# A change to a kernel

A Trainium2 kernel in raw Bass. Each change is traced through the code before it is run; then its result is given, and at the end why.

## The inputs

From the reference program:

~~~python
D_MODEL = 1024
BATCH = 1
SEQ = 2048
DEPTH = 1
F32 = jnp.float32
EPS = 1e-6
N_MEM = 256
D_MIX = D_MODEL
D_A = D_MIX // 4
D_B = D_MIX // 4
D_C = D_MIX // 4
D_D = D_MIX - D_A - D_B - D_C
HG_HEADS = 4
HG_DK = D_A // HG_HEADS
HG_DV = D_A // HG_HEADS
HG_CHUNK = 64
LRU_BLOCKS = 4
LRU_BW = D_B // LRU_BLOCKS
LRU_CONV = 4
LRU_C = 8.0
S5_GROUP = 16
S5_GROUPS = D_C // S5_GROUP
S5_STATE = 64
RW_HEADS = 4
RW_HD = D_D // RW_HEADS
RW_DECAY_LORA = 32
RW_A_LORA = 32
RW_G_LORA = 64
RW_LN_EPS = 64e-5
P_D = 3 * D_D + RW_DECAY_LORA + RW_A_LORA + RW_G_LORA
XA_HEADS = 4
XA_HD = D_MODEL // XA_HEADS
D_FF = 2816
FFN_CONV = 3
IN_SIZES = (D_A, D_A, D_A, D_A, D_B, D_B, D_C, P_D)
P_IN = sum(IN_SIZES)
IN_SPLITS = tuple(int(v) for v in np.cumsum(IN_SIZES)[:-1])
RW_SPLITS = tuple(int(v) for v in np.cumsum((D_D, D_D, D_D, RW_DECAY_LORA, RW_A_LORA, RW_G_LORA))[:-1])
kernel_name = 'hymba_style_hgrn2_rglru_s5_rwkv7_hybrid'
~~~

The reference program's inputs, by name, type and shape:

~~~text
x: float32 [1, 2048, 1024]
mem: float32 [1, 256, 1024]
lb_param: float32 [1, 256]
mix_norm: float32 [1, 1024]
w_in: float32 [1, 1024, 2688]
w_out: float32 [1, 1024, 1024]
hg_norm: float32 [1, 256]
lru_conv_w: float32 [1, 4, 256]
lru_conv_b: float32 [1, 256]
lru_wa: float32 [1, 4, 64, 64]
lru_ba: float32 [1, 4, 64]
lru_wx: float32 [1, 4, 64, 64]
lru_bx: float32 [1, 4, 64]
lru_lam: float32 [1, 4, 64]
lru_norm: float32 [1, 256]
s5_a_re: float32 [1, 16, 64]
s5_a_im: float32 [1, 16, 64]
s5_log_dt: float32 [1, 16]
s5_b_re: float32 [1, 16, 64, 16]
s5_b_im: float32 [1, 16, 64, 16]
s5_c_re: float32 [1, 16, 16, 64]
s5_c_im: float32 [1, 16, 16, 64]
s5_d: float32 [1, 256]
s5_w_glu: float32 [1, 256, 256]
s5_b_glu: float32 [1, 256]
s5_norm: float32 [1, 256]
rw_mu: float32 [1, 896]
rw_w0: float32 [1, 256]
rw_w_up: float32 [1, 32, 256]
rw_a0: float32 [1, 256]
rw_a_up: float32 [1, 32, 256]
rw_g_up: float32 [1, 64, 256]
rw_k_k: float32 [1, 256]
rw_k_a: float32 [1, 256]
rw_r_k: float32 [1, 4, 64]
rw_ln_g: float32 [1, 256]
rw_ln_b: float32 [1, 256]
xa_norm: float32 [1, 1024]
xa_mem_norm: float32 [1, 1024]
xa_wq: float32 [1, 1024, 1024]
xa_wkv: float32 [1, 1024, 2048]
xa_wo: float32 [1, 1024, 1024]
ffn_norm: float32 [1, 1024]
ffn_w_up: float32 [1, 1024, 5632]
ffn_conv_w: float32 [1, 3, 5632]
ffn_conv_b: float32 [1, 5632]
ffn_w_down: float32 [1, 2816, 1024]
final_norm: float32 [1024]
~~~

## The kernel

This version passes the check below. Parts that the changes do not touch are left out, as marked.

~~~python
from contextlib import ExitStack
import concourse.bass as bass
import numpy as np
from concourse import mybir
F32 = mybir.dt.float32
F32R = mybir.dt.float32r
I32 = mybir.dt.int32
ALU = mybir.AluOpType
ACT = mybir.ActivationFunctionType
AX_X = mybir.AxisListType.X
P = 128
SEQ, D_MODEL, N_MEM = 2048, 1024, 256
KT = D_MODEL // P
G2 = 2
TB = 512
NB = SEQ // TB
TC = 128
# ... lines 18 to 23 left out
HD = 64
# ... lines 25 to 34 left out
SCAN = ("q", "k", "cum", "r", "kp", "kk", "b", "csig")
LATE = ("ag", "dg", "bonus", "yb", "yc")
class Signal:
    def __init__(self, sem, n=1, unit=1, seed=0):
        self.sem, self.n, self.unit, self.seed = sem, n, unit, seed
    def at(self, p, k=None, back=0):
        k = self.n if k is None else k + 1
        return self.sem, p * (self.n * self.unit) + ((self.seed - back) * self.n + k) * self.unit
# ... lines 43 to 45 left out
    def __init__(self, engine, sem, p=0, n=0):
        self.engine, self.sem, self.p, self.n, self.k = engine, sem, p, n, 0
    def done(self, instruction, signal=None, k=0):
        if signal is None:
            instruction.then_inc(self.sem, 1)
            self.k += 1
            self.engine.wait_ge(self.sem, self.p * self.n + self.k)
        else:
            instruction.then_inc(signal.sem, 1)
            self.engine.wait_ge(*signal.at(self.p, k))
    def check(self):
        assert self.k == self.n, f"{self.k} instructions of its own in a pass, {self.n} were said"
def load_constants(nc, ctx, mixers, D):
    def sb(name, shape, dt=F32):
        return ctx.enter_context(nc.sbuf_tensor(name, shape, dt))
# ... lines 61 to 69 left out
    C = {"prm": prm, "ident": cst[:, 0:P], "headones": cst[:, P:2 * P], "ones": cst[:, 2 * P:3 * P], "reset": cst[:, 3 * P:],
         "pair_mask": masks[:, 0:2 * P].rearrange("p (m n) -> p m n", m=2),
         "level_mask": masks[:, 2 * P:].rearrange("p (m n) -> p m n", n=HD),
         "lora": lora, "lru_w": lru_w, "loaded": sem("constants_loaded"), "loaded_n": 5 * 16,
# ... lines 74 to 85 left out
    with nc.Block() as block:
        @block.sync
        def _(sp):
            for dst, src in ((prm[:], D["prm"]), (cst[:], D["cst"]), (masks[:], D["masks"]), (lora[:], D["lora"]),
                             (lru_w[:], D["lru_w"])):
                sp.dma_start(dst, src).then_inc(C["loaded"], 16)
        @block.scalar
        def _(act):
            own = Own(act, own_a)
            act.wait_ge(C["loaded"], C["loaded_n"])
            own.done(act.activation(d[5], cols("lru_lam", G2), ACT.Abs))
            own.done(act.activation(d[5], d[5], ACT.Exp, scale=-1.0))
            own.done(act.activation(d[5], d[5], ACT.Ln, bias=1.0))
        @block.vector
        def _(dve):
            own = Own(dve, own_v)
            dve.wait_ge(C["loaded"], C["loaded_n"])
# ... lines 103 to 114 left out
def project_and_prepare(nc, ctx, D, C):
    with ExitStack() as mem:
        def sb(name, shape, dt=F32):
            return mem.enter_context(nc.sbuf_tensor(name, shape, dt))
# ... lines 119 to 135 left out
        T["cum"], T["h"] = T["e"], T["gi"]
# ... lines 137 to 145 left out
        col, ident, headones, ones = C["col"], C["ident"], C["headones"], C["ones"]
# ... lines 147 to 236 left out
        def _(pe):
            for s in (proj_done, vaux_done):
                s.seed_by(pe)
            pe.wait_ge(C["loaded"], C["loaded_n"])
            def turn_block(p):
                pe.wait_ge(*xn_ready.at(p))
                for k in range(KT):
                    if k >= 2:
                        pe.wait_ge(*hn_ready.at(p, k - 2))
                    for j in range(CB):
                        mm = pe.transpose(turn[:, k % 2, j * P:(j + 1) * P], x_t[:, j, k * P:(k + 1) * P], ident)
                    mm.then_inc(turned.sem, 1)
            def run(p, has_next):
# ... lines 250 to 254 left out
                def small_products(n):
# ... lines 256 to 273 left out
                    if n in (16, 17):
                        t = n - 16
                        dve_bank_free(4 + t)
                        for j in range(CB):
                            mm = pe.transpose(aux_v[:, j * P:(j + 1) * P], z[:, 5 + t, 1 + j * P:1 + (j + 1) * P], ident)
                        mm.then_inc(vaux_done.sem, 1)
                def with_tokens_across(m):
                    pe.wait_ge(*proj_out.at(p, TOK + m))
                    pe.wait_ge(*aux_out.at(p, 10 + m - 2))
                    for j in range(CB):
                        mm = pe.transpose(aux_a[:, m % 2, j * P:(j + 1) * P], late_tile(m)[:, j * P:(j + 1) * P], ident)
# ... lines 285 to 310 left out
        def _(act):
# ... lines 312 to 328 left out
            def run(p, has_next):
# ... lines 330 to 379 left out
                own.done(act.activation(T["e"][:], T["e"][:], ACT.Exp, scale=-1.0))
                act.wait_ge(*f_clamped.at(p))
                own.done(act.activation(T["ag"][:], T["ag"][:], ACT.Exp, scale=-1.0))
                for t in range(G2):
                    act.wait_ge(*csig_done.at(p, t))
                    act.activation(T["decay"][:, t], T["gr"][:, t], ACT.Exp, scale=C["log_a"][:, t:t + 1]).then_inc(a_ready.sem, 1)
# ... lines 386 to 421 left out
        def _(dve):
# ... lines 423 to 446 left out
            def run(p, has_next):
# ... lines 448 to 505 left out
                for t in range(G2):
                    own.done(dve.tensor_tensor_scan(T["cum"][:, t], chunk_start, T["e"][:, t], 0.0, ALU.mult, ALU.add))
# ... lines 508 to 532 left out
                dve.wait_ge(*b_root.at(p))
                own.done(dve.reciprocal(T["inv"][:, 0], T["inv"][:, 0]))
                for t in range(G2):
                    own.done(dve.scalar_tensor_tensor(T["h"][:, t], T["h"][:, t], col("lru_norm", t), T["inv"][:, 0],
                                                      ALU.mult, ALU.mult), *((dve_end,) if t else ()))
                own.check()
            mean_square(0)
            scale_block(0)
            gained(0)
            blocks(nc.vector.Fori, run)
def scan_chunks(nc, ctx, D, C):
    with ExitStack() as mem:
        def sb(name, shape, dt=F32):
            return mem.enter_context(nc.sbuf_tensor(name, shape, dt))
        def bank(name, shape):
            return mem.enter_context(nc.psum_tensor(name, shape, F32))
        def sig(name, n=1, unit=1, seed=0):
            return Signal(nc.alloc_semaphore(name), n, unit, seed)
        H = G2 * 2
        NL = len(LEVELS)
        NI = NL - 2
        MID = TC // 2 - 1
        feats = [sb(f"feats{u}", [P, len(SCAN) - 1, G2, TC]) for u in range(2)]
        cs = [sb(f"cs{u}", [P, G2, 1 + TC]) for u in range(2)]
        va = [sb(f"va{u}", [P, G2 * P]) for u in range(2)]
        vd = [sb(f"vd{u}", [P, G2 * P]) for u in range(2)]
        halves = [sb(f"halves{u}", [P, NL, G2, TC]) for u in range(2)]
        e_from = [sb(f"e_from{u}", [P, G2, 1 + TC]) for u in range(2)]
        e_to = [sb(f"e_to{u}", [P, G2, TC]) for u in range(2)]
        kr = [sb(f"kr{u}", [P, G2, 2, TC]) for u in range(2)]
# ... lines 563 to 569 stand in the diff
        scores_a = [sb(f"scores_a{u}", [P, H, TC]) for u in range(2)]
        low = sb("low", [P, H, HD])
        corner_d = [sb(f"corner_d{u}", [P, H, HD]) for u in range(2)]
        first = sb("first_off", [P, H, HD])
        off = sb("off", [P, NI, H, HD])
        inv_start = sb("inv_start", [P, H, HD])
        invs = sb("invs", [P, 2, H, HD])
        w = sb("w", [P, H, HD])
        corner_y = sb("corner_y", [P, H, HD])
        inv = [sb(f"inv{u}", [P, H, TC]) for u in range(2)]
        bk_tok = [sb(f"bk_tok{u}", [P, 2, G2, TC]) for u in range(2)]
        kc_tok = [sb(f"kc_tok{u}", [P, G2, TC]) for u in range(2)]
        rhs = sb("rhs", [P, H, HD])
        sa = sb("sa", [P, H, HD])
        state_a = [sb(f"state_a{u}", [P, G2, HD]) for u in range(2)]
        state_d = [sb(f"state_d{u}", [P, G2, HD]) for u in range(2)]
        grown_a = sb("grown_a", [P, G2, HD])
        grown_d = sb("grown_d", [P, G2, HD])
        oy = [sb(f"oy{u}", [P, 2, G2, TC]) for u in range(2)]
        ps_t = bank("ps_t", [P, 2, TB])
        ps_k = bank("ps_k", [P, 2, TB])
        ps_g = bank("ps_g", [P, 2, TB])
        ps_q = bank("ps_q", [P, 2, TB])
        ident, level_mask, pair_mask = C["ident"], C["level_mask"], C["pair_mask"]
        eye = level_mask[:, NI + 1:NI + 2]
        Q, K, CUM, R, KP, KK, B = range(len(SCAN) - 1)
        BR, KPK, KPR = range(3)
        loaded = [sig(f"loaded{u}", 2, 16) for u in range(2)]
        v_loaded = [sig(f"v_loaded{u}", 2, 16) for u in range(2)]
        mids, exp_d, kr_ready = (sig(n) for n in ("mids", "exp_d", "kr_ready"))
        exponents, exp_a, halves_ready = sig("exponents", 2), sig("exp_a", 2), sig("halves_ready")
        exp_qk, qk_ready = sig("exp_qk"), sig("qk_ready")
        t_done, low_out, corner_out = sig("t_done"), sig("low_out"), sig("corner_out")
        first_inv, off_ready = sig("first_inv"), sig("off_ready", NI)
        kinds_done, kinds_out = sig("kinds_done", 2), sig("kinds_out", 3)
# ... lines 605 to 608 left out
        turned_k, tok_out = sig("turned_k"), sig("tok_out", 1, 1, 1)
        pairs_a, scored_a, raw_used = sig("pairs_a", 2), sig("scored_a", 2), sig("raw_used")
        diag_out = sig("diag_out", 1, 1, 1)
# ... lines 612 to 624 left out
        def heads(mask, n):
            return mask.broadcast_to([P, H, n])
# ... lines 627 to 631 left out
        def _(sp):
            for s in stored:
                s.seed_by(sp)
            def load(p, u):
                at = bass.ds(p, 1)
                for dst, src in ((feats[u][:], D["scan"][at, :, 0:len(SCAN) - 1]), (cs[u][:, :, 1:], D["scan"][at, :, len(SCAN) - 1])):
                    names = " ".join("bcd"[:len(src.shape) - 2])
                    sp.dma_start(dst, src.rearrange(f"a p {names} -> (a p) {names}")).then_inc(loaded[u].sem, 16)
# ... lines 640 to 643 left out
            def run(i, k, u, steps, has_b):
# ... lines 645 to 650 left out
                if has_b:
# ... lines 652 to 659 left out
        def _(pool):
# ... lines 661 to 664 left out
            def prepare(p, k, u):
                pool.wait_ge(*loaded[u].at(k))
                q, kk, cum = feats[u][:, Q], feats[u][:, K], feats[u][:, CUM]
                for part in PARTS:
                    for m in part:
                        b = LEVELS[m]
                        (c0, c1), (x0, x1) = sides(cum, b), sides(halves[u][:, m], b)
                        middle = c0[:, :, :, b - 1:b].broadcast_to([P, G2, TC // (2 * b), b])
                        pool.tensor_tensor(x0, middle, c0, ALU.subtract)
                        last = pool.tensor_tensor(x1, c1, middle, ALU.subtract)
                    last.then_inc(exponents.sem, 1)
                for n, part in enumerate(PARTS):
                    pool.wait_ge(*exp_a.at(p, n))
                    for m in part:
                        b = LEVELS[m]
                        (k0, _), (_, q1), (x0, x1) = sides(kk, b), sides(q, b), sides(halves[u][:, m], b)
                        pool.tensor_tensor(x0, x0, k0, ALU.mult)
                        last = pool.tensor_tensor(x1, x1, q1, ALU.mult)
                last.then_inc(halves_ready.sem, 1)
            def run(i, k, u, steps, has_b):
                if steps > 0:
                    n = i + 1
                    pool.wait_ge(*low_out.at(n))
                    pool.wait_ge(*inv_out.at(n - 1)) if has_b else None
                    for m in range(NI):
                        pool.tensor_tensor(off[:, m], low[:], heads(level_mask[:, m + 1:m + 2], HD), ALU.mult).then_inc(off_ready.sem, 1)
                if steps > 1:
                    if has_b:
                        pool.wait_ge(*scored_a.at(i, 1))
                    prepare(i + 2, k + 1, u)
            pool.wait_ge(C["loaded"], C["loaded_n"])
            prepare(0, 0, 0)
            iterations(run)
        @block.scalar
        def _(act):
            act.wait_ge(C["prepared"], 1)
            for s in (cx_out, tok_out, oy_out, diag_out):
# ... lines 702 to 708 stand in the diff
                act.activation(s[:, 3], s[:, 1], ACT.Exp)
                act.activation(s[:, 4], s[:, 2], ACT.Exp, scale=DECAY).then_inc(exp_d.sem, 1)
            def prepare_a(p, u):
                cum = feats[u][:, CUM]
# ... lines 713 to 719 stand in the diff
                act.activation(halves[u][:, at], halves[u][:, at], ACT.Exp).then_inc(exp_a.sem, 1)
            def triangles_out(n, v):
                act.wait_ge(*t_done.at(n))
                act.activation(low[:].rearrange("p (q t) n -> p q (t n)", q=2), ps_t[:, :, 0:G2 * HD], ACT.Copy).then_inc(low_out.sem, 1)
                act.activation(corner_d[v][0:HD].rearrange("p (q t) n -> p q (t n)", q=2), ps_t[0:HD, :, G2 * HD:2 * G2 * HD],
                               ACT.Copy).then_inc(corner_out.sem, 1)
            def run(i, k, u, steps, has_b):
                n, v = i + 1, 1 - u
                has_a, has_prep = steps > 0, steps > 1
                if has_a:
                    act.wait_ge(*x0_done.at(n))
                    act.activation(invs[:].rearrange("p a h n -> p a (h n)"), ps_g[:, :, 2 * P:], ACT.Copy).then_inc(x0_out.sem, 1)
                if has_b:
                    act.wait_ge(*rhs_done.at(i))
                    act.activation(rhs[:].rearrange("p (q t) n -> p q (t n)", q=2), ps_t[:, :, 2 * G2 * HD:3 * G2 * HD], ACT.Copy,
                                   scale=-1.0).then_inc(rhs_ready.sem, 1)
                if has_b:
                    act.wait_ge(*sa_done.at(i))
                    act.activation(sa[:].rearrange("p h n -> p (h n)"), ps_t[:, 1, 0:H * HD], ACT.Copy).then_inc(sa_ready.sem, 1)
                for level in range(NI - 1):
                    if has_a:
                        act.wait_ge(*x_done.at(n, level))
                        act.activation(invs[:].rearrange("p a h n -> p a (h n)"), ps_g[:, :, 2 * P:], ACT.Copy).then_inc(x_out.sem, 1)
                    if level == 0 and has_b:
                        act.wait_ge(*scored_a.at(i, 1))
                        for j in range(2):
                            last = act.activation(scores_a[u][rows(j), :, rows(j)], diag_a[rows(j)], ACT.Copy)
# ... lines 747 to 759 stand in the diff
                if has_a:
                    act.wait_ge(*x_done.at(n, NI - 1))
                    act.activation(invs[0:HD, 0].rearrange("p h n -> p (h n)"), ps_g[0:HD, 0, 2 * P:], ACT.Copy)
                    for j in range(2):
                        last = act.activation(inv[v][rows(j), :, rows(j)], ps_g[rows(j), 1, 2 * P:].rearrange("p (h n) -> p h n", n=HD), ACT.Copy)
                    last.then_inc(inv_out.sem, 1)
                    if has_prep:
                        triangles_out(n + 1, u)
                    act.wait_ge(*turned_k.at(n))
                    act.activation(bk_tok[v][:].rearrange("p a t n -> p (a t n)"), ps_k[:, 0], ACT.Copy)
                    act.activation(kc_tok[v][:].rearrange("p t n -> p (t n)"), ps_k[:, 1, 0:G2 * TC], ACT.Copy).then_inc(tok_out.sem, 1)
                    act.wait_ge(*cx_done.at(n))
                    act.activation(inv[v][0:HD, :, HD:], ps_g[0:HD, 1, 0:2 * P].rearrange("p (h n) -> p h n", n=HD), ACT.Copy, scale=-1.0).then_inc(cx_out.sem, 1)
            act.wait_ge(*loaded[0].at(0))
            prepare_d(0, 0)
            exp_halves(0, 0, 0)
            exp_halves(0, 0, 1)
            prepare_a(0, 0)
            triangles_out(0, 0)
            iterations(run)
        @block.vector
        def _(dve):
            start = Own(dve, own["start"])
            dve.wait_ge(C["prepared"], 1)
            zeros = [x[u][:] for u in range(2) for x in (state_a, state_d, scores_a, scores_d, inv)]
            for x in (*zeros, diag_a[:], cs[0][:, :, 0:1], cs[1][:, :, 0:1]):
                last = dve.memset(x, 0.0)
            start.done(last)
            dve.wait_ge(C["loaded"], C["loaded_n"])
            states.seed_by(dve)
            def hold(sem, value):
# ... lines 791 to 797 stand in the diff
            def prepare_kr(p, u):
                f = feats[u]
                dve.wait_ge(*exp_d.at(p))
                dve.tensor_tensor(kr[u][:, :, 0], f[:, KK], e_from[u][:, :, 0:TC], ALU.mult)
                dve.tensor_tensor(kr[u][:, :, 1], f[:, R], e_from[u][:, :, 1:], ALU.mult)
                dve.tensor_tensor(bk[u][:, 0], f[:, B], e_to[u][:], ALU.mult)
                dve.tensor_tensor(bk[u][:, 1], f[:, KP], e_to[u][:], ALU.mult).then_inc(kr_ready.sem, 1)
            def prepare_qk(p, u):
                f = feats[u]
                dve.wait_ge(*exp_qk.at(p))
                dve.tensor_tensor(qc[u][:], qc[u][:], f[:, Q], ALU.mult)
# ... lines 809 to 816 stand in the diff
                me.done(dve.tensor_tensor(grown_d[:], b[:, 2 * P:3 * P].rearrange("p (t n) -> p t n", t=G2), state_d[u][:], ALU.add))
                dve.tensor_tensor(state_a[1 - u][:], b[:, 3 * P:].rearrange("p (t n) -> p t n", t=G2), grown_a[:], ALU.add)
                dve.tensor_tensor(state_d[1 - u][:], grown_d[:], grow[:].rearrange("p (t n) -> p t n", n=1).broadcast_to([P, G2, HD]),
                                  ALU.mult).then_inc(states.sem, 1)
                me.check()
            def kind(v, c, at):
                m = 0 if c == KPK else 1
                mask = pair_mask[:, m:m + 1].bitcast(I32).rearrange("p a (b n) -> p a b n", b=1).broadcast_to([P, 2, G2, TC])
                dve.copy_predicated(scores_d[v][:, c].rearrange("p (q t) n -> p q t n", q=2), mask,
                                    ps_k[:, :, at:at + G2 * TC].rearrange("p q (t n) -> p q t n", t=G2)).then_inc(kinds_out.sem, 1)
            def pick(me, m, at):
                mask = level_mask[:, m:m + 1].bitcast(I32).rearrange("p a (b n) -> p a b n", b=1).broadcast_to([P, 2, G2, HD])
                return dve.copy_predicated(diag_a[:].rearrange("p (q t) n -> p q t n", q=2), mask,
                                           ps_q[:, :, at * P:(at + 1) * P].rearrange("p q (t n) -> p q t n", t=G2))
            def wait_own(me, last):
                last.then_inc(me.sem, 1)
                me.k += 1
                hold(me.sem, me.p * me.n + me.k)
            def start_inverse(n):
                dve.wait_ge(*low_out.at(n))
                me.done(dve.tensor_tensor(first[:], low[:], heads(level_mask[:, 0:1], HD), ALU.mult))
                dve.tensor_tensor(inv_start[:], heads(eye, HD), first[:], ALU.subtract).then_inc(first_inv.sem, 1)
            me = Own(dve, own["dve_a"])
            def run(i, k, u, steps, has_b):
                n, v = i + 1, 1 - u
                has_a, has_prep = steps > 0, steps > 1
                def multiply(level):
                    dve.wait_ge(*y_done.at(n, level))
                    dve.tensor_tensor(w[:], heads(eye, HD), ps_g[:, 0, 0:2 * P].rearrange("p (h n) -> p h n", n=HD),
                                      ALU.subtract).then_inc(w_ready.sem, 1)
                if has_a:
                    hold(*out_done.at(n, back=2))
                    hold(*kinds_done.at(n, 0))
                    kind(v, KPK, 0)
                    kind(v, BR, G2 * TC)
                    multiply(0)
# ... lines 853 to 858 stand in the diff
                    wait_own(me, pick(me, NI + 1, 0))
                    wait_own(me, pick(me, 0, 1))
                    wait_own(me, pick(me, 1, 2))
                    pick(me, 2, 3).then_inc(scored_a.sem, 1)
                if has_b and has_a:
# ... lines 864 to 871 stand in the diff
                    if has_b:
                        dve.wait_ge(*out_done.at(i))
                    prepare_kr(i + 2, u)
                if has_a:
                    multiply(4)
                    dve.wait_ge(*cy_done.at(n))
                    dve.tensor_copy(corner_y[HD:].rearrange("p h n -> p (h n)"), ps_g[HD:, 0, 0:2 * P]).then_inc(cy_out.sem, 1)
                if has_prep:
                    start_inverse(n + 1)
                if has_a:
                    dve.wait_ge(*pairs_a.at(n, 1))
                    dve.tensor_copy(scores_a[v][0:HD, :, HD:].rearrange("p (q t) n -> p q t n", q=2),
                                    ps_q[0:HD, :, 3 * P:].rearrange("p q (t n) -> p q t n", t=G2))
                    hold(*scored_a.at(n, 0))
                    wait_own(me, pick(me, 3, 0))
                    wait_own(me, pick(me, 4, 1))
                    pick(me, 5, 2).then_inc(scored_a.sem, 1)
            prepare_mid(0, 0, 0)
            prepare_kr(0, 0)
            start_inverse(0)
            iterations(run)
        @block.tensor
        def _(pe):
            pe.wait_ge(C["loaded"], C["loaded_n"])
            out_done.seed_by(pe)
            def hold(at):
                pe.wait_ge(*at)
            def blocks():
                return ((j, rows(j)) for j in range(2))
            def new(transposed, half, h):
                return ps_g[rows(half), transposed, 2 * P + h * HD:2 * P + (h + 1) * HD]
            def triangles(n, v):
# ... lines 904 to 906 left out
                for t in range(G2):
                    for q, j in ((0, 0), (1, 1), (0, 1), (1, 0)):
                        pe.matmul(ps_t[rows(j), q, t * HD:(t + 1) * HD], bk[v][rows(q), 0, t, rows(j)], kr[v][rows(q), t, 0, rows(j)],
                                  start=True, stop=True)
                for t in range(G2):
                    for q in range(2):
                        mm = pe.matmul(ps_t[0:HD, q, (G2 + t) * HD:(G2 + t + 1) * HD], bk[v][rows(q), 0, t, 0:HD],
                                       kr[v][rows(q), t, 0, HD:], start=True, stop=True)
                mm.then_inc(t_done.sem, 1)
            def kind(v, c, at):
                for t in range(G2):
                    for q in range(2):
                        mm = pe.matmul(ps_k[:, q, at + t * TC:at + (t + 1) * TC], bk[v][rows(q), 0 if c == BR else 1, t],
                                       kr[v][rows(q), t, 0 if c == KPK else 1], start=True, stop=True)
                return mm
            def first_inverse(n):
                hold(first_inv.at(n))
                hold(cx_out.at(n, back=1))
                for h in range(H):
                    for j, r in blocks():
                        pe.matmul(new(0, j, h), inv_start[r, h], ident[r, r], start=True, stop=True)
                    for j, r in blocks():
                        mm = pe.matmul(new(1, 1 - j, h), ident[r, r], inv_start[r, h], start=True, stop=True)
                mm.then_inc(x0_done.sem, 1)
            def off_times(n, level):
                hold(off_ready.at(n, level))
                hold(x_out.at(n, level - 1) if level else x0_out.at(n))
                for h in range(H):
                    for j, r in blocks():
                        mm = pe.matmul(ps_g[rows(1 - j), 0, h * HD:(h + 1) * HD], off[r, level, h], invs[r, 0, h], start=True, stop=True)
                mm.then_inc(y_done.sem, 1)
            def new_inverse(n, level):
                hold(w_ready.at(n, level))
                last = level == NI - 1
                for h in range(H):
                    for j, r in blocks():
                        if not last or j == 1:
                            pe.matmul(new(0, 1 - j, h), invs[r, 1, h], w[r, h], start=True, stop=True)
                    for j, r in blocks():
                        mm = pe.matmul(new(1, 1 - j if last else j, h), w[r, h], invs[r, 1, h], start=True, stop=True)
                mm.then_inc(x_done.sem, 1)
# ... lines 948 to 957 left out
            def pairs(v, m, at):
                f, x = feats[v], halves[v]
                for t in range(G2):
                    if m == 0:
                        for q in range(2):
                            mm = pe.matmul(ps_q[0:HD, q, at * P + t * HD:at * P + (t + 1) * HD], x[rows(q), m, t, 0:HD], x[rows(q), m, t, HD:],
                                           start=True, stop=True)
                        continue
                    for q, j in ((0, 0), (1, 1), (0, 1), (1, 0)):
                        lhs, rhs_ = (f[rows(q), K, t], f[rows(q), Q, t]) if m is None else (x[rows(q), m, t],) * 2
                        mm = pe.matmul(ps_q[rows(j), q, at * P + t * HD:at * P + (t + 1) * HD], lhs[:, rows(j)], rhs_[:, rows(j)],
                                       start=True, stop=True)
                return mm
            def right_sides(i, k, u):
                hold(states.at(i, back=1))
                hold(v_loaded[u].at(k))
                hold(kinds_out.at(i))
                def to(q, t):
                    return ps_t[:, q, 2 * P + t * HD:2 * P + (t + 1) * HD]
                for t in range(G2):
                    for q in range(2):
                        pe.matmul(to(q, t), scores_d[u][:, KPK, slot(q, t)], vd[u][:, head(q, t)], start=t == 0, stop=False,
                                  skip_group_check=True)
                for t in range(G2):
                    for q in range(2):
                        mm = pe.matmul(to(q, t), kr[u][rows(q), t, 0], state_d[u][rows(q), t], start=False, stop=True, skip_group_check=True)
                mm.then_inc(rhs_done.sem, 1)
            def solved(i, u):
                hold(rhs_ready.at(i))
                hold(cx_out.at(i))
                for h in range(H):
                    mm = pe.matmul(ps_t[:, 1, h * HD:(h + 1) * HD], inv[u][:, h], rhs[:, h], start=True, stop=True)
                mm.then_inc(sa_done.sem, 1)
            def grown(i, u):
                hold(sa_ready.at(i))
                hold(tok_out.at(i))
                for t in range(G2):
                    for q in range(2):
                        pe.matmul(ps_t[rows(q), 1, 3 * P + t * HD:3 * P + (t + 1) * HD], kc_tok[u][:, t, rows(q)], va[u][:, head(q, t)],
                                  start=True, stop=True)
                for t in range(G2):
                    for q in range(2):
                        to = ps_t[rows(q), 1, 2 * P + t * HD:2 * P + (t + 1) * HD]
# ... lines 1001 to 1014 stand in the diff
                        mm = pe.matmul(ps_t[rows(q), 0, (part * G2 + t) * TC:(part * G2 + t + 1) * TC],
# ... lines 1016 to 1021 stand in the diff
                kind(v, BR, G2 * TC).then_inc(kinds_done.sem, 1)
            def run(i, k, u, steps, has_b):
                n, v = i + 1, 1 - u
                has_a, has_prep = steps > 0, steps > 1
                if has_a:
                    hold(corner_out.at(n))
                    first_inverse(n)
                if has_b:
                    if not has_a:
                        hold(oy_out.at(i, back=1))
                    right_sides(i, k, u)
                if has_a:
                    off_times(n, 0)
                if has_b:
                    solved(i, u)
                if has_a:
                    new_inverse(n, 0)
                    hold(kinds_out.at(n, 1))
                    kind(v, KPR, 0).then_inc(kinds_done.sem, 1)
                    off_times(n, 1)
                    hold(halves_ready.at(n))
                    hold(scored_a.at(n - 1, 1)) if has_b else None
                    hold(qk_ready.at(n))
                    pairs(v, None, 0).then_inc(raw_used.sem, 1)
                    pairs(v, 6, 1)
                    new_inverse(n, 1)
                    pairs(v, 5, 2)
                    pairs(v, 4, 3).then_inc(pairs_a.sem, 1)
                if has_b:
                    grown(i, u)
# ... lines 1052 to 1078 stand in the diff
                if has_prep:
                    first_kinds(n + 1, u)
            triangles(0, 0)
            first_kinds(0, 0)
            iterations(run)
def state_space(nc, ctx, D, C):
    with ExitStack() as mem:
        def sb(name, shape, dt=F32):
            return mem.enter_context(nc.sbuf_tensor(name, shape, dt))
        def sig(name, n=1, unit=1, seed=0):
            return Signal(nc.alloc_semaphore(name), n, unit, seed)
        NG, NP, GC = 16, 64, 16
        L = P // GC
        NS = SEQ // L
        HALF = NS // 2
        STEPS = NS.bit_length() - 1
        NBANK = 8
        raw = sb("s5_raw", [P, 3, NG])
        b_in, c_in = sb("b_in", [P, 2, NG, GC]), sb("c_in", [P, 2, NG, GC])
        d_skip = sb("d_skip", [P, NG])
        sign = sb("sign", [P, 2])
        corner = sb("corner", [P, P])
        w_glu = sb("w_glu", [P, G2, G2, P])
        v = [sb(f"s5_v{n}", [P, NG]) for n in range(8)]
        re, im = sb("pow_re", [P, L + 1, NG]), sb("pow_im", [P, L + 1, NG])
        sre, sim = sb("sgn_re", [P, L + 1, NG]), sb("sgn_im", [P, L + 1, NG])
        simb = sb("sgn_imb", [P, L + 1, NG])
        mr, mi = sb("step_re", [P, 2, NG]), sb("step_im", [P, 2, NG])
        coef = sb("coef", [P, 2, NG, 2])
        b_bar = sb("b_bar", [P, 2, NG, GC])
# ... lines 1109 to 1124 left out
        ident, ones, col = C["ident"], C["ones"], C["col"]
        loaded, u_in = sig("s5_loaded", 7, 16), sig("u_in", 1, 16)
# ... lines 1127 to 1143 left out
        def _(sp):
            for dst, src in ((raw, "s5_raw"), (b_in, "s5_b"), (c_in, "s5_c"), (d_skip, "s5_d"), (sign, "s5_sign"),
                             (corner, "s5_corner"), (w_glu, "s5_glu")):
                sp.dma_start(dst[:], D[src]).then_inc(loaded.sem, 16)
# ... lines 1148 to 1156 left out
        def _(act):
            me = Own(act, own_a)
            act.wait_ge(*loaded.at(0))
            me.done(act.activation(v[0][:], raw[:, 2], ACT.Exp), dt_done)
            act.wait_ge(*decay_arg.at(0))
            me.done(act.activation(v[1][:], v[1][:], ACT.Exp))
# ... lines 1163 to 1191 left out
        def _(dve):
# ... lines 1193 to 1199 left out
            dve.wait_ge(*loaded.at(0))
# ... lines 1201 to 1236 left out
            def wide(x):
                return x.rearrange("p (g c) -> p g c", c=1).broadcast_to([P, NG, GC])
# ... lines 1239 to 1251 left out
            def make_step(n):
# ... lines 1253 to 1264 left out
                me.done(tt(step[n % 2][:].rearrange("p g (a m) -> p g a m", a=2),
                           corner[:].rearrange("p (b a m) -> p b a m", a=2, b=1).broadcast_to([P, NG, 2, NP]),
                           c.rearrange("p g (a b) -> p g a b", b=1).broadcast_to([P, NG, 2, NP]), MUL), m_ready, n)
            make_step(0)
            for n in range(4):
                dve.wait_ge(*t_done.at(0, n))
                for g in range(4 * n, 4 * n + 4):
                    last = stt(taps[:, g], ident, d_skip[:, g:g + 1], ps[:, n, g % 4 * P:(g % 4 + 1) * P], MUL, ADD)
# ... lines 1273 to 1312 left out
        def _(pe):
            pe.wait_ge(C["loaded"], C["loaded_n"])
            pe.wait_ge(*u_grouped.at(0))
            u4 = gate[:].rearrange("p h (g m) -> p h g m", g=NG)
            for n in range(NBANK):
                for g in (2 * n, 2 * n + 1):
                    for half in range(2):
                        at = (g % 2 * 2 + half) * P
                        mm = pe.transpose(ps[:, n, at:at + P], u4[:, half, g], ident)
                mm.then_inc(u_turned.sem, 1)
            pe.wait_ge(*loaded.at(0))
# ... lines 1324 to 1334 left out
            for n in range(4):
                pe.wait_ge(*u_out.at(0, 4 + n))
                for g in range(4 * n, 4 * n + 4):
                    mm = pe.transpose(ps[:, 4 + n, g % 4 * P:(g % 4 + 1) * P], w_p[:, g].rearrange("p s c -> p (s c)"), ident)
# ... lines 1339 to 1365 left out
            for n in range(NBANK):
                half, t, j = n // 4, n // 2 % 2, n % 2 * 4
                pe.wait_ge(*y_out.at(0, max(n, 4 * half + 3)))
                for k in range(4):
                    mm = pe.transpose(ps[:, n, k * P:(k + 1) * P], y_sub[:, half, j + k, t * P:(t + 1) * P], ident)
# ... lines 1371 to 1384 left out
def mix_out(nc, ctx, D, C):
    with ExitStack() as mem:
        def sb(name, shape, dt=F32):
            return mem.enter_context(nc.sbuf_tensor(name, shape, dt))
# ... lines 1389 to 1407 left out
        loaded = [sig(f"m_loaded{u}", 3, 16) for u in range(2)]
# ... lines 1409 to 1411 left out
        S = {n: sig("m_" + n, 1, 1, seed) for n, seed in names.items()}
# ... lines 1413 to 1426 left out
        def _(sp):
            def load(p, u):
                at = bass.ds(p, 1)
                sp.dma_start(oy[u][:], D["oy"][at].rearrange("a p k t n -> (a p) k t n")).then_inc(loaded[u].sem, 16)
                sp.dma_start(late[u][:], D["late"][at, :, 0:3].rearrange("a p k t n -> (a p) k t n")).then_inc(loaded[u].sem, 16)
                sp.dma_start(whole[u][:, G2:3 * G2].rearrange("p (k t) n -> p k t n", t=G2),
                             D["late"][at, :, 3:5].rearrange("a p k t n -> (a p) k t n")).then_inc(loaded[u].sem, 16)
            def load_x(p, u):
                sp.dma_start(x_t[u][:], D["x"][bass.ds(p * TC, TC)]).then_inc(x_loaded[u].sem, 16)
            def hold(at):
                sp.wait_ge(*at)
                sp.sem_inc(sp_hold, 1)
# ... lines 1439 to 1504 left out
        def _(act):
            def fin_sq(p, u, i):
                act.wait_ge(*loaded[u].at(i))
# ... lines 1508 to 1591 left out
def attend_memory(nc, ctx, D, C):
    with ExitStack() as mem:
        def sb(name, shape, dt=F32):
            return mem.enter_context(nc.sbuf_tensor(name, shape, dt))
# ... lines 1596 to 1603 left out
        ident, col, cols = C["ident"], C["col"], C["cols"]
        with ExitStack() as pre:
# ... lines 1606 to 1630 left out
            with nc.Block() as block:
# ... lines 1632 to 1688 left out
                def _(pe):
                    pe.wait_ge(*m_scaled.at(0))
                    for k in range(KT):
                        for j in range(MT):
                            mm = pe.transpose(ps[:, k, j * P:(j + 1) * P], m_t[:, j, k * P:(k + 1) * P], ident)
# ... lines 1694 to 1751 left out
        S = {n: sig("s3_" + n) for n in names}
# ... lines 1753 to 1771 left out
            def hold(at):
                sp.wait_ge(*at)
                sp.sem_inc(own["sp_hold"], 1)
# ... lines 1775 to 1799 left out
        def _(pe):
            def turn(ps, src, ready, dones, p):
                pe.wait_ge(*S[ready].at(p))
                for b in range(2):
                    for k in range(4):
                        mm = pe.transpose(ps[:, b, k * P:(k + 1) * P], src[:, (4 * b + k) * P:(4 * b + k + 1) * P], ident)
# ... lines 1806 to 1845 left out
        def _(act):
# ... lines 1847 to 1857 left out
            def parts(i, c, has_two_before, has_before, has_next, has_two_next):
# ... lines 1859 to 1862 left out
                for h in range(XA_HEADS):
                    s = ps_s[:, h // 2, h % 2 * N_MEM:(h % 2 + 1) * N_MEM]
                    last = act.activation(prob[:, h], s, ACT.Exp, bias=top[:, h:h + 1], scale=SCALE,
# ... lines 1866 to 1882 left out
        def _(dve):
# ... lines 1884 to 1895 left out
            def gain(name, b):
                return cols(name, KT)[:, 4 * b:4 * b + 4].rearrange("p (k n) -> p k n", n=1).broadcast_to([P, 4, TC])
# ... lines 1898 to 1916 left out
            def parts(i, c, has_two_before, has_before, has_next, has_two_next):
# ... lines 1918 to 1928 left out
                dve.tensor_tensor(prob[:], prob[:], total[:].rearrange("p (h m) -> p h m", m=1).broadcast_to([P, XA_HEADS, N_MEM]),
# ... lines 1930 to 1950 left out
def gated_mlp(nc, ctx, D, C):
    with ExitStack() as mem:
        def sb(name, shape, dt=F32):
            return mem.enter_context(nc.sbuf_tensor(name, shape, dt))
# ... lines 1955 to 1958 left out
        UP, DOWN, ITEMS = 0, FF_T, 2 * FF_T + 2
# ... lines 1960 to 1975 left out
        loaded = [sig(f"ring_in{u}", ITEMS // 2, 16, 1) for u in range(2)]
# ... lines 1977 to 1999 left out
        def _(sp):
            for s in loaded:
# ... lines 2002 to 2007 left out
            def load_up(p, f, u):
                dst = slot(p, UP + f, u).rearrange("p (g n) -> p g n", g=2)
                sp.dma_start(dst, D["w_up"][bass.ds(f, 1)].rearrange("a p g n -> (a p) g n")).then_inc(loaded[u].sem, 16)
            def load_hn(p, u):
                dst = slot(p - 1, HN + u, u).rearrange("p (k n) -> p k n", n=TB)
                src = D["h3t"][u * KT // 2:(u + 1) * KT // 2, :, bass.ds(p * TB, TB)]
                sp.dma_start(dst, src.rearrange("k p n -> p k n")).then_inc(loaded[u].sem, 16)
            for u in range(2):
                sp.dma_start(loads[:, u].rearrange("p (k n) -> p k n", n=TB),
                             D["h3t"][u * KT // 2:(u + 1) * KT // 2, :, 0:TB].rearrange("k p n -> p k n")).then_inc(loaded[u].sem, 16)
# ... lines 2018 to 2020 left out
            def run(p, has_next):
# ... lines 2022 to 2025 left out
                for f in range(FF_T):
# ... lines 2027 to 2029 left out
                    sp.dma_start(slot(p, down(f, has_next), f % 2)[:, 0:D_MODEL], D["w_down"][f]).then_inc(loaded[f % 2].sem, 16)
# ... lines 2031 to 2076 left out
        def _(act):
            act.sem_inc(high.sem, 2 * FF_T)
            up_out.seed_by(act)
            def take(p, index, u, dst, n):
                act.wait_ge(*loaded[u].at(p, index))
# ... lines 2082 to 2222 left out
    at, n = {}, 0
    for name, a in parts.items():
        at[name] = n
        n += a.shape[1]
    return np.ascontiguousarray(np.concatenate(list(parts.values()), 1)), at
def constants():
    t = np.arange(P)
    heads = (t[:, None] // HD == t[None] // HD)
    reset = np.broadcast_to((np.arange(TB) % TC != 0), (P, TB))
    cst = np.concatenate([np.eye(P), heads, np.ones((P, P)), reset], 1).astype(np.float32)
    s, t = t[:, None], t[None]
    pairs = np.concatenate([s < t, s <= t], 1)
    s, t = s % HD, t[:, :HD]
    levels = [(s // (2 * b) == t // (2 * b)) & (s % (2 * b) < b) & (t % (2 * b) >= b) for b in LEVELS[:0:-1]] + [s == t]
    return cst, np.concatenate([pairs, *levels], 1).astype(np.float32)
def lay_out(i):
# ... lines 2239 to 2255 left out
    a["s5_raw"] = np.stack([stack([x.T, x.T]) for x in (i["s5_a_re"][0], i["s5_a_im"][0],
                                                        np.broadcast_to(i["s5_log_dt"][0][:, None], (16, HD)))], 1)
# ... lines 2258 to 2274 left out
    a["final_gain"] = np.broadcast_to(i["final_norm"], (P, D_MODEL))
# ... lines 2276 to 2278 left out
def build(nc, D):
    with ExitStack() as ctx:
        with ExitStack() as mixers:
            C = load_constants(nc, ctx, mixers, D)
# ... lines 2283 to 2301 left out
~~~

## The check

Each version is built for the chip and then run in the instruction-level simulator with its race detector on. The run must end, and the outputs must be finite and agree with the reference within bounds. A version can fail by a data race, a semaphore race, a deadlock, NaN or inf, wrong values, a read of memory that it has not written, or a refusal by the build. The simulator fills memory that was never written with NaN and refuses most reads of bytes that still belong to an earlier tile.

## Change 1, to the kernel above

~~~diff
--- before.py
+++ after.py
@@ -563,7 +563,7 @@
         bk = [sb(f"bk{u}", [P, 2, G2, TC]) for u in range(2)]
         qc = [sb(f"qc{u}", [P, G2, TC]) for u in range(2)]
         kc = [sb(f"kc{u}", [P, G2, TC]) for u in range(2)]
-        small = [sb(f"small{u}", [P, 6, G2]) for u in range(2)]
+        small = [sb(f"small{u}", [P, 6, G2]) for u in range(3)]
         grow = sb("grow", [P, G2])
         scores_d = [sb(f"scores_d{u}", [P, 3, H, TC]) for u in range(2)]
         diag_a = sb("diag_a", [P, H, HD])
@@ -702,7 +702,7 @@
                 s.seed_by(act)
             def prepare_d(p, u):
                 act.wait_ge(*mids.at(p))
-                s = small[u]
+                s = small[p % 3]
                 for t in range(G2):
                     act.activation(e_from[u][:, t], cs[u][:, t], ACT.Exp, bias=s[:, 0, t:t + 1], scale=DECAY)
                     act.activation(e_to[u][:, t], cs[u][:, t, 1:], ACT.Exp, bias=s[:, 1, t:t + 1], scale=-DECAY)
@@ -713,7 +713,7 @@
                 act.activation(qc[u][:], cum, ACT.Exp)
                 for t in range(G2):
                     act.activation(kc[u][:, t], cum[:, t], ACT.Exp, bias=cum[:, t, TC - 1:TC], scale=-1.0)
-                act.activation(small[u][:, 5], cum[:, :, TC - 1], ACT.Exp).then_inc(exp_qk.sem, 1)
+                act.activation(small[p % 3][:, 5], cum[:, :, TC - 1], ACT.Exp).then_inc(exp_qk.sem, 1)
             def exp_halves(p, u, n):
                 act.wait_ge(*exponents.at(p, n))
                 at = slice(0, 3) if n == 0 else slice(3, NL)
@@ -747,13 +747,14 @@
                         last.then_inc(diag_out.sem, 1)
                     if level == 0 and has_prep:
                         exp_halves(i + 2, u, 0)
-                    if level == 1 and has_b:
+                    if level == 1 and has_prep:
+                        act.wait_ge(*loaded[u].at(k + 1))
+                        prepare_d(i + 2, u)
+                    if level == 2 and has_b:
                         act.wait_ge(*out_done.at(i))
                         act.wait_ge(*stored[u].at(k, back=1))
                         act.activation(oy[u][:].rearrange("p k t n -> p (k t n)"), ps_t[:, 0], ACT.Copy).then_inc(oy_out.sem, 1)
                     if level == 2 and has_prep:
-                        act.wait_ge(*loaded[u].at(k + 1))
-                        prepare_d(i + 2, u)
                         exp_halves(i + 2, u, 1)
                     if level == 3 and has_prep:
                         prepare_a(i + 2, u)
@@ -791,7 +792,7 @@
                 dve.wait_ge(sem, value)
             def prepare_mid(p, k, u):
                 dve.wait_ge(*loaded[u].at(k))
-                mid, s = cs[u][:, :, 1 + MID], small[u]
+                mid, s = cs[u][:, :, 1 + MID], small[p % 3]
                 dve.tensor_scalar(s[:, 0], mid, -DECAY, None, ALU.mult)
                 dve.tensor_scalar(s[:, 1], mid, DECAY, None, ALU.mult)
                 dve.tensor_tensor(s[:, 2], cs[u][:, :, TC], mid, ALU.subtract).then_inc(mids.sem, 1)
@@ -809,8 +810,8 @@
                 dve.tensor_tensor(kc[u][:], kc[u][:], f[:, K], ALU.mult).then_inc(qk_ready.sem, 1)
             def state_steps(i, u):
                 me = Own(dve, own["dve_b"], i, 2)
-                dve.tensor_tensor(grow[:], small[u][:, 4], small[1 - u][:, 3], ALU.mult)
-                me.done(dve.tensor_tensor(grown_a[:], state_a[u][:], small[u][:, 5].rearrange("p (t n) -> p t n", n=1).broadcast_to([P, G2, HD]),
+                dve.tensor_tensor(grow[:], small[i % 3][:, 4], small[(i + 1) % 3][:, 3], ALU.mult)
+                me.done(dve.tensor_tensor(grown_a[:], state_a[u][:], small[i % 3][:, 5].rearrange("p (t n) -> p t n", n=1).broadcast_to([P, G2, HD]),
                                           ALU.mult))
                 dve.wait_ge(*ds_done.at(i))
                 b = ps_t[:, 1]
@@ -853,6 +854,8 @@
                     prepare_qk(n, v)
                     hold(*kinds_done.at(n, 1))
                     kind(v, KPR, 0)
+                    if has_prep:
+                        prepare_mid(i + 2, k + 1, u)
                     multiply(1)
                     hold(*pairs_a.at(n, 0))
                     hold(*diag_out.at(n, back=1))
@@ -864,8 +867,6 @@
                     state_steps(i, u)
                 if has_a:
                     multiply(2)
-                if has_prep:
-                    prepare_mid(i + 2, k + 1, u)
                 if has_a:
                     multiply(3)
                 if has_prep:
@@ -1001,14 +1002,15 @@
                         pe.matmul(to, bk_tok[u][:, 1, t, rows(q)], vd[u][:, head(q, t)], start=True, stop=False)
                         mm = pe.matmul(to, bk_tok[u][:, 0, t, rows(q)], sa[:, slot(q, t)], start=False, stop=True)
                 mm.then_inc(ds_done.sem, 1)
-            def outputs(i, u):
+            def outputs_of_state(i, u):
                 hold(qk_ready.at(i))
-                hold(diag_out.at(i))
                 for part, state, x in ((0, state_a[u], qc[u]), (1, state_d[u], None)):
                     for t in range(G2):
                         for q in range(2):
                             pe.matmul(ps_t[rows(q), 0, (part * G2 + t) * TC:(part * G2 + t + 1) * TC], state[rows(q), t],
                                       kr[u][rows(q), t, 1] if part else x[rows(q), t], start=part == t == 0, stop=False, skip_group_check=True)
+            def outputs(i, u):
+                hold(diag_out.at(i))
                 for part, t, lhs, scores in [(part, t, lhs, scores) for t in range(G2)
                                              for part, lhs, scores in ((0, va, scores_a[u]), (1, sa, scores_d[u][:, BR]), (1, vd, scores_d[u][:, KPR]))]:
                     for q in range(2):
@@ -1016,6 +1018,14 @@
                                        sa[:, slot(q, t)] if lhs is sa else lhs[u][:, head(q, t)], scores[:, slot(q, t)],
                                        start=False, stop=True, skip_group_check=True)
                 mm.then_inc(out_done.sem, 1)
+            def turn_tokens(n, v):
+                hold(kinds_out.at(n, 2))
+                for m in range(2):
+                    for t in range(G2):
+                        pe.transpose(ps_k[:, 0, (2 * m + t) * TC:(2 * m + t + 1) * TC], bk[v][:, m, t], ident)
+                for t in range(G2):
+                    mm = pe.transpose(ps_k[:, 1, t * TC:(t + 1) * TC], kc[v][:, t], ident)
+                mm.then_inc(turned_k.sem, 1)
             def first_kinds(n, v):
                 hold(tok_out.at(n, back=1))
                 kind(v, KPK, 0)
@@ -1052,27 +1062,23 @@
                 if has_a:
                     off_times(n, 2)
                 if has_b:
+                    outputs_of_state(i, u)
+                if has_a:
+                    new_inverse(n, 2)
+                if has_b:
                     outputs(i, u)
                 if has_a:
-                    new_inverse(n, 2)
-                    hold(kinds_out.at(n, 2))
-                    hold(qk_ready.at(n))
-                    for m in range(2):
-                        for t in range(G2):
-                            pe.transpose(ps_k[:, 0, (2 * m + t) * TC:(2 * m + t + 1) * TC], bk[v][:, m, t], ident)
-                    for t in range(G2):
-                        mm = pe.transpose(ps_k[:, 1, t * TC:(t + 1) * TC], kc[v][:, t], ident)
-                    mm.then_inc(turned_k.sem, 1)
                     off_times(n, 3)
                     hold(scored_a.at(n, 0))
                     pairs(v, 3, 0)
                     pairs(v, 2, 1)
                     new_inverse(n, 3)
+                    turn_tokens(n, v)
                     off_times(n, 4)
+                    pairs(v, 1, 2)
                     new_inverse(n, 4)
                     if has_prep:
                         triangles(n + 1, u)
-                    pairs(v, 1, 2)
                     pairs(v, 0, 3).then_inc(pairs_a.sem, 1)
                     corner_times(n)
                     corner_inverse(n, v)
~~~

### Trace

1. The hunks, in order.
 - `small`: two buffers become three, each `[P, 6, G2]`.
 - ACT `prepare_d` and `prepare_a` address `small[p % 3]`.
 - ACT `run`: `prepare_d(i + 2, u)` goes from level 2 to level 1. The `oy` copy out of `ps_t[:, 0]` goes from level 1 to level 2.
 - DVE `prepare_mid` uses `small[p % 3]`; `state_steps` uses `small[i % 3]` and `small[(i + 1) % 3]`.
 - DVE `run`: `prepare_mid` moves from behind `multiply(2)` to ahead of `multiply(1)`.
 - PE: `outputs` splits into `outputs_of_state` (`hold(qk_ready)`) and `outputs` (`hold(diag_out)`). `turn_tokens` gets its own function.
 - PE `run`: state products go before `new_inverse(n, 2)` and the rest after it. `turn_tokens` goes behind `new_inverse(n, 3)` and drops its `qk_ready` hold. `pairs(v, 1, 2)` goes ahead of `new_inverse(n, 4)`.

2. Can `p % 3` index a Python list? `iterations` is left out. The printed `me = Own(dve, own["dve_a"])` has p=0, n=0, and its Python counter `k` grows over all passes. A wait value of `me.p * me.n + me.k` can only be right if every pass is traced separately. So `i` is a Python int. The third buffer costs 6*2*4 = 48 bytes a partition.

3. Slots of `small`. The prologue fills slot 0 for chunk 0. The pass i=-1 has n=0, v=0, u=1 and prepares chunk 1 in slot 1. Pass 0 prepares chunk 2 in slot 2, while `state_steps(0)` reads slot 0 columns 4, 5 and slot 1 column 3. Pass 1 prepares chunk 3 in slot 0; `state_steps(1)` reads slots 1 and 2. Pass 7 prepares chunk 9 in slot 0 and reads slots 1 and 2. Pass 15 prepares nothing if there are 16 chunks. Its read of slot (16 % 3)=1 column 3 has no chunk 16 behind it, but finds chunk 13's written value. The result is only a next state that no later chunk uses. With two buffers it likewise read an old value, and NaN is excluded since the bytes were written.

4. Does the new early write hit a reader? In pass 1, slot 0 columns 0..2 are overwritten. ACT read them in `prepare_d(0)`, and DVE has passed `exp_d.at(0)` in `prepare_kr`. Columns 3 and 4 are rewritten by ACT only after `mids.at(3)`. That increment follows `state_steps(0)` on DVE, where `me.done` and the later tensor ops come after the `grow` read; the Trainium skill's VectorE queue is strict FIFO. The `grow` read precedes an instruction whose completion was waited for by `me.done`, and column 5's read is that instruction. Closed.

5. Are the new values there when read? Column 3 of chunk i+1 comes from `prepare_d(i+1)` in pass i-1, and DVE met `exp_d` in `prepare_kr(i+1)`. Column 5 of chunk i is covered by `exp_qk` in `prepare_qk(i)`. Columns 0..2 are covered by `mids`. All sides use the same `p % 3`.

6. Does the earlier `loaded[u].at(k + 1)` wait on DVE form a cycle? It now precedes `w_ready(n,1)`. The load routine's waits in SP `run` are left out. In the old order ACT level 0 already ran `exp_halves(i + 2, u, 0)`, which needs Pool's `exponents` and hence that load, before `x_out(n,1)`. So the load could not depend on `off_times(n,2)` or `out_done(i)`. The remaining window is what PE signals between `new_inverse(n,1)` and `off_times(n,2)`: `x_done(n,1)`, `pairs_a(n,0)`, `ds_done(i)`. The visible readers of `feats[u]` and `cs[u]` for chunk i all ran in pass i-1, so none of these is a natural condition. The printed lines show no cycle, though SP's own are unseen.

7. ACT at level 1 waits `mids(i+2)`. DVE reaches `prepare_mid` after `kinds_done.at(n, 1)`, which PE gives after `new_inverse(n, 0)`; ACT's level 0 copy follows that `x_done`. ACT reaches level 1 only after `x_done(n,1)`, which itself needs `multiply(1)`, behind `prepare_mid`. So `mids` is already up. `e_from[u]` and `e_to[u]` were last read by `prepare_kr(i)`, before `mids(i+2)` in DVE order. `prepare_kr(i+2)` waits `exp_d`, now supplied at level 1.

8. The `oy` copy at level 2. PE runs `off_times(n,2)`, state products, `new_inverse(n,2)`, `outputs(i)`, then `off_times(n,3)` with a hold on `x_out(n,2)`. ACT copies level 2, gives `x_out`, then waits `out_done(i)`. PE needs only `diag_out(i)` (level 0) for that. `w_ready(n,2)` needs `state_steps(i)`, whose `ds_done(i)` comes from the earlier `grown`. No cycle.

9. Is bank `ps_t[:, 0]` safe? `outputs_of_state` overwrites it with `start` only at part==t==0. Its former contents were read out: triangles by `corner_out(n)`, right sides by `rhs_ready(i)`, held in `solved`. `diag_out` guarded only `scores_a`, still held before `outputs`. Between the halves PE issues `new_inverse(n,2)`, writing `ps_g` only, so no `start` clears the bits of the open group. ACT's only `ps_t` read there is after `out_done`; DVE reads bank 1.

10. Does `triangles(n+1, u)` overwrite bank 0 before the later `oy` copy? Its own holds are left out. But `off_times(n, 4)` holds `x_out.at(n, 3)`, an ACT instruction behind the level 2 copy in a strict FIFO queue. `x_done` and `x_out` counts stay as before. Closed without the hidden lines.

11. Rewrites of operands: `kr[u]` and `bk[u]` for i+2 wait `out_done(i)`, which follows `outputs_of_state` on PE, whose matmuls complete in program order. `qc[u]` is rewritten at ACT level 3, after ACT's `out_done(i)` at level 2. `state_a[u]` and `state_d[u]` are rewritten by `state_steps(i+1)`, after `ds_done(i+1)`. `sa` is rewritten next pass, also after that ACT wait.

12. `turn_tokens`: its lost `qk_ready.at(n)` hold still stands before `pairs(v, None, 0)` in the same pass. `kinds_out.at(n, 2)` clears both `ps_k` banks of DVE reads. ACT waits `turned_k` only after `x_done(n,4)` and `t_done(n+1)`, both later on PE, whose path needs no `tok_out` until `first_kinds`. `kc[v]` and `bk[v]` are rewritten only in later passes, after `turned_k(n)` or `out_done(n)`.

13. `pairs(v, 1, 2)` writes `ps_q` columns 256..383. `scored_a.at(n, 0)` was held before `pairs(v, 3, 0)`, so all first-group picks have finished. DVE's next `ps_q` read waits `pairs_a.at(n, 1)`, still given after the last pair. DVE's `multiply(4)` reads `ps_g`, so there is no bank overlap. `x_out(n,3)` still separates ACT's `ps_g` read from `off_times(n,4)`.

14. Last pass, has_a false: PE runs `right_sides`, `solved`, `grown`, both output halves, with `oy_out` of the previous chunk held at the top. ACT runs level 2 for `oy` in `range(NI - 1)`, which is 4 levels since `off_times` goes up to 4, so level 2 exists.

15. The riskiest new access is the early write of `small` beside `state_steps`; the three slots and `mids` close it. Next is the delayed bank 0 copy, closed by `hold(x_out.at(n, level - 1) ...)` in `off_times(n, 4)`. The residual doubt is SP's hidden load waits. No fault follows from the printed lines, so the forecast is a pass.

Verdict before the run: it passes the check (chance of passing: 90 in 100).

### Result

The version passed the check. It also gave the right result on a Trainium2 chip.

## Why change 1 passed

A near version failed with a data race:

~~~text
RaceCondition: Single-core race (core 0)
READ(small0) without proper synchronization with prior op WRITE(small0) which is Activation instruction #392, but this READ is only synchronized with Activation instructions through #384.
Prior Instruction I-4391 : ACT Activation out=[dt.float32@small0_set+8:[[12, 128], [1, 2]]] in=[dt.float32@small0_set+4:[[12, 128], [1, 2]], 0, -0.6065306597126334, 0] func=ActivationFunctionType.Exp  update:S[exp_d]++1
Current Instruction I-5189 : DVE TensorTensor out=[dt.float32@grow_set:[[2, 128], [1, 2]]] in=[dt.float32@small0_set+8:[[12, 128], [1, 2]], dt.float32@small1_set+6:[[12, 128], [1, 2]]] op=AluOpType.mult 
~~~

From that version to this one:

~~~diff
--- before.py
+++ after.py
@@ -564,5 +564,5 @@
         qc = [sb(f"qc{u}", [P, G2, TC]) for u in range(2)]
         kc = [sb(f"kc{u}", [P, G2, TC]) for u in range(2)]
-        small = [sb(f"small{u}", [P, 6, G2]) for u in range(2)]
+        small = [sb(f"small{u}", [P, 6, G2]) for u in range(3)]
         grow = sb("grow", [P, G2])
         scores_d = [sb(f"scores_d{u}", [P, 3, H, TC]) for u in range(2)]
@@ -703,5 +703,5 @@
             def prepare_d(p, u):
                 act.wait_ge(*mids.at(p))
-                s = small[u]
+                s = small[p % 3]
                 for t in range(G2):
                     act.activation(e_from[u][:, t], cs[u][:, t], ACT.Exp, bias=s[:, 0, t:t + 1], scale=DECAY)
@@ -714,5 +714,5 @@
                 for t in range(G2):
                     act.activation(kc[u][:, t], cum[:, t], ACT.Exp, bias=cum[:, t, TC - 1:TC], scale=-1.0)
-                act.activation(small[u][:, 5], cum[:, :, TC - 1], ACT.Exp).then_inc(exp_qk.sem, 1)
+                act.activation(small[p % 3][:, 5], cum[:, :, TC - 1], ACT.Exp).then_inc(exp_qk.sem, 1)
             def exp_halves(p, u, n):
                 act.wait_ge(*exponents.at(p, n))
@@ -793,5 +793,5 @@
             def prepare_mid(p, k, u):
                 dve.wait_ge(*loaded[u].at(k))
-                mid, s = cs[u][:, :, 1 + MID], small[u]
+                mid, s = cs[u][:, :, 1 + MID], small[p % 3]
                 dve.tensor_scalar(s[:, 0], mid, -DECAY, None, ALU.mult)
                 dve.tensor_scalar(s[:, 1], mid, DECAY, None, ALU.mult)
@@ -811,6 +811,6 @@
             def state_steps(i, u):
                 me = Own(dve, own["dve_b"], i, 2)
-                dve.tensor_tensor(grow[:], small[u][:, 4], small[1 - u][:, 3], ALU.mult)
-                me.done(dve.tensor_tensor(grown_a[:], state_a[u][:], small[u][:, 5].rearrange("p (t n) -> p t n", n=1).broadcast_to([P, G2, HD]),
+                dve.tensor_tensor(grow[:], small[i % 3][:, 4], small[(i + 1) % 3][:, 3], ALU.mult)
+                me.done(dve.tensor_tensor(grown_a[:], state_a[u][:], small[i % 3][:, 5].rearrange("p (t n) -> p t n", n=1).broadcast_to([P, G2, HD]),
                                           ALU.mult))
                 dve.wait_ge(*ds_done.at(i))
~~~

The tightest place is `small` once `prepare_mid(i + 2, ...)` and `prepare_d(i + 2, u)` run ahead of `state_steps(i, u)`. The near version has the `[... for u in range(2)]` form of `small`, so chunk i + 2 shares a buffer with chunk i. Its message shows exactly this. ACT writes `small0_set+8` (column 4, since 4 * 2 = 8) from column 2 and increments `exp_d`. DVE then reads `small0` column 4 and `small1` column 3 for `grow`, synchronised only through Activation #384, while the write is #392. DVE waits for that `exp_d` later, in `prepare_kr(i + 2, u)`. Such a wait placed earlier would still have given chunk i + 2's value.

With `small[p % 3]`, chunks i, i + 1 and i + 2 occupy three different buffers. Slot i % 3 is next written for chunk i + 3 in pass i + 1. Its DVE writes stand behind `state_steps(i, u)` in a strict FIFO queue. ACT's writes wait for `mids`, which DVE increments after those reads. In the starting kernel, `prepare_mid` stood behind `state_steps`, so `act.wait_ge(*mids.at(p))` protected two buffers.

The deciding rule comes from the code and the message: a buffer may be refilled only after its last reader. The Trainium skill adds that engines are ordered only through semaphores.

The trace in hindsight. The forecast was right. Steps 3 and 4 decided it: three distinct slots, then reuse ordered by `mids`.

Step 3 is false where it says of pass 15 "Its read of slot (16 % 3)=1 column 3 has no chunk 16 behind it". `state_steps(i, u)` stands under `if has_b and has_a:`, and step 14 itself takes `has_a` as false there, so no such read occurs, and none occurred with two buffers either, against that step's last sentence. The finding is unaffected.

Step 6 is false where it says that the visible readers of `feats[u]` and `cs[u]` for chunk i "all ran in pass i-1". Pool's `prepare`, `prepare_mid`, `prepare_d`, `prepare_kr` and `prepare_a` for chunk i ran in pass i - 2, or in the prologue for chunk 0; only `prepare_qk` and the `pairs(v, None, 0)` products ran in pass i - 1. All of them still precede pass i, so that step's conclusion stands.

Step 2 inferred the Python-int index from `me.k`, as `iterations` is left out. Steps 6 and 15 rested on SP's unseen waits. The pass settles that the index builds and that the earlier `loaded` wait does not deadlock in the simulator. The chip run, reported separately, also gave the right result.

To carry over. When a preparation step for chunk i + 2 moves ahead of a consumer of chunk i, list every small side buffer it refills as well as the large ones, and check that either the slot count or a semaphore keeps the refill off the values still to be read.
